# A change to a kernel

A Trainium2 kernel in raw Bass. Each change is traced through the code before it is run; then its result is given, and at the end why.

## The inputs

From the reference program:

~~~python
D_MODEL = 1024
BATCH = 1
SEQ = 512
DEPTH = 2
DEC_BATCH = 8
DEC_SEQ = 8
PAST_LEN = 2048
PAGE_SIZE = 128
N_MIXERS = 2
N_MLA_LAYERS = (DEPTH + N_MIXERS - 1) // N_MIXERS
N_SSM_LAYERS = DEPTH // N_MIXERS
N_HEADS = 16
D_NOPE = 64
D_ROPE = 32
D_V = 64
Q_LORA = 512
KV_LORA = 256
ROPE_THETA = 10000.0
Q_BLOCK = 128
D_IN_MLA = Q_LORA + KV_LORA + D_ROPE
GROUP_SIZE = 16
N_GROUPS = D_MODEL // GROUP_SIZE
STATE_DIM = 64
DT_MIN = 1e-3
DT_MAX = 1e-1
D_FF = 4 * D_MODEL
EPS = 1e-6
kernel_name = "hybrid_mla_s5_decoder_step"
~~~

The reference program's inputs, by name, type and shape:

~~~text
x_prompt: float32 [1, 512, 1024]
x_sample: float32 [8, 8, 1024]
cache_ckv: float32 [1, 160, 128, 256]
cache_kpe: float32 [1, 160, 128, 32]
state_ssm_re: float32 [1, 8, 64, 64]
state_ssm_im: float32 [1, 8, 64, 64]
page_table: int32 [8, 16]
norm_mix: float32 [2, 1024]
norm_mlp: float32 [2, 1024]
norm_final: float32 [1024]
mla_w_in: float32 [1, 1024, 800]
mla_q_norm: float32 [1, 512]
mla_kv_norm: float32 [1, 256]
mla_w_q_up: float32 [1, 512, 1536]
mla_w_kv_up: float32 [1, 256, 2048]
mla_w_o: float32 [1, 1024, 1024]
ssm_a_re: float32 [1, 64, 64]
ssm_a_im: float32 [1, 64, 64]
ssm_log_dt: float32 [1, 64]
ssm_b_re: float32 [1, 64, 64, 16]
ssm_b_im: float32 [1, 64, 64, 16]
ssm_c_re: float32 [1, 64, 16, 64]
ssm_c_im: float32 [1, 64, 16, 64]
ssm_d: float32 [1, 1024]
ssm_w_glu: float32 [1, 1024, 2048]
mlp_w1: float32 [2, 1024, 4096]
mlp_w2: float32 [2, 4096, 1024]
~~~

## The kernel

This version passes the check below. Parts that the changes do not touch are left out, as marked.

~~~python
from contextlib import ExitStack
import math
import concourse.bass as bass
# ... lines 4 to 9 stand in the diff
ds = bass.ds
P = 128
D = 1024
KT = D // P
SEQ, DEC_B, DEC_Q = 512, 8, 8
NS = DEC_B * DEC_Q
N = SEQ + NS
HALF = N // 2
HEADS, NOPE, ROPE, DV = 16, 64, 32, 64
QL_D, KV_D = 512, 256
# ... lines 20 to 22 left out
BLK = SEQ // P
PAGES, PAGE = 16, 128
PAST = PAGES * PAGE
FF = 4 * D
EPS = 1e-6
NEG = -1e30
GROUPS, GS, ST = 64, 16, 64
GP = GROUPS // 2
T = 8
# ... lines 32 to 38 stand in the diff
class Tally:
    def __init__(self, sem):
        self.sem, self.n, self.i, self.stride, self.k = sem, 0, None, 0, 0
    def add(self, k=1):
# ... lines 43 to 56 left out
def build(nc, I, O):
    ctx = ExitStack()
    with ctx:
        def sb(name, shape, dt=F32):
# ... lines 61 to 71 stand in the diff
        ropeq = sb("ropeq", [P, N])
        ropek = sb("ropek", [P, N])
        cmask = sb("cmask", [P, P])
        nmask = sb("nmask", [P, DEC_Q])
        vecs = sb("vecs", [P, VROWS])
        sq = sb("sq", [P, 2, N])
# ... lines 78 to 80 left out
        tmpa = sb("tmpa", [P, 2, N])
# ... lines 82 to 84 left out
        offset = [0]
# ... lines 86 to 106 left out
        offset[0] = mark
        SW = PAST + DEC_Q
        S = view(2 * SW).rearrange("p (a n) -> p a n", a=2)
        PT = view(PAST).rearrange("p (g n) -> p g n", g=PAGES)
        PTN = view(P)
        cT = view(2 * 2 * 256).rearrange("p (a r n) -> p a r n", a=2, r=2)
        kpT = view(2 * 256).rearrange("p (a n) -> p a n", a=2)
# ... lines 114 to 125 stand in the diff
        PW = view(20 * GP).rearrange("p (a q) -> p a q", a=20)
# ... lines 127 to 133 left out
        offset[0] = 0
# ... lines 135 to 138 left out
        offset[0] = 0
        view = in_arena
        U = view(GROUPS * NC).rearrange("p (g c) -> p g c", g=GROUPS)
# ... lines 142 to 148 stand in the diff
        bank23 = ctx.enter_context(nc.psum_tensor("bank23", [P, 2, 512], F32))
        bank45 = ctx.enter_context(nc.psum_tensor("bank45", [P, 2, 512], F32))
        bank6 = ctx.enter_context(nc.psum_tensor("bank6", [P, 512], F32))
        bank7 = ctx.enter_context(nc.psum_tensor("bank7", [P, 512], F32))
        pair = [bank01, bank23]
# ... lines 154 to 160 left out
        x_in = sem("x_in")
# ... lines 162 to 169 stand in the diff
        sq_used = sem("sq_used")
# ... lines 171 to 173 left out
        h_ready = sem("h_ready")
        z_ready = sem("z_ready")
# ... lines 176 to 194 left out
        dt_done, dt_sb, ov_done, ol_sb, olt_done, olt_sb = (
            sem("dt_done"), sem("dt_sb"), sem("ov_done"), sem("ol_sb"), sem("olt_done"), sem("olt_sb"))
        wkvf_in, os_done, os_sb = sem("wkvf_in"), sem("os_done"), sem("os_sb")
# ... lines 198 to 201 left out
        hd_out, u_in, mi_zero, mi_in, bst_in, cs_in, h0_in = (
            sem("hd_out"), sem("u_in"), sem("mi_zero"), sem("mi_in"), sem("bst_in"), sem("cs_in"),
# ... lines 204 to 206 left out
        yc_done, yc_sb, yb_done, yb_sb, g_sb = (sem("yc_done"), sem("yc_sb"), sem("yb_done"),
                                                sem("yb_sb"), sem("g_sb"))
# ... lines 209 to 237 stand in the diff
        w_o = I["mla_w_o"][0].rearrange("(k p) n -> p k n", p=P)
        w_glu = I["ssm_w_glu"][0].rearrange("(k p) n -> p k n", p=P)
        w_up = [I["mlp_w1"][i].rearrange("(k p) n -> p k n", p=P) for i in range(2)]
        w_down = [I["mlp_w2"][i].rearrange("(k p) n -> p k n", p=P) for i in range(2)]
        def col(w, k0, m):
            return w[:, k0:k0 + 8, m * P:(m + 1) * P] if isinstance(m, int) else w[:, k0:k0 + 8, ds(m * P, P)]
        def apart(eng):
            eng.sem_inc(waited, 1)
# ... lines 246 to 253 stand in the diff
            sp.dma_start(cmask[:, :], I["c_cmask"]).then_inc(const_in, 16)
# ... lines 255 to 263 left out
            sp.dma_start(ptab[:, :], I["page_table"].rearrange("a b -> (a b)").rearrange("(o n) -> o n", o=1))\
# ... lines 265 to 276 stand in the diff
            sp.dma_start(nat[0:GP, 2, 0:2], I["ssm_log_dt"][0].rearrange("(q a) -> q a", a=2)).then_inc(s5_in, 16)
            for a, part in enumerate(("re", "im")):
                sp.dma_start(Bn[:, a, :, :], I[f"ssm_b_{part}"][0].rearrange("g p i -> (g p) i")
# ... lines 280 to 285 stand in the diff
                for h in range(2):
                    sp.dma_start(wq[:, :, h, 0:HD], w_qup[:, :, ds(p * (2 * HD) + h * HD, HD)]).then_inc(hw_in, 16)
                for r in range(2):
                    for c in range(2):
                        sp.dma_start(wkv[:, r, c, :, :],
                                     w_kvup[:, r, ds(p * (2 * P), 2 * P)].rearrange("p (h c n) -> p c h n", h=2, c=2)
                                     [:, c]).then_inc(hw_in, 16)
            with sp.Fori(0, PAIRS) as p:
# ... lines 294 to 299 stand in the diff
                    for g in range(PAGES):
                        r = sp.value_load(ptab[0:1, ds(i * (2 * PAGES) + (par * PAGES + g), 1)],
                                          min_val=0, max_val=I["cache_ckv"].shape[1] - 1)
                        sp.dma_start(pages[:, par, g, :], I["cache_ckv"][0][ds(r, 1)].rearrange("o p n -> (o p) n"))\
# ... lines 304 to 336 stand in the diff
                sp.dma_start(h0n[:, 2 * a:2 * a + 2, :],
# ... lines 338 to 340 left out
            for r in range(T):
                sp.dma_start(U[GS * r:GS * r + GS, :, :],
# ... lines 343 to 357 stand in the diff
                apart(pool)
                pool.dma_start(BSTD[:, :, ds(c * QC, QC), :], bstc[:, :, :, :]).then_inc(prep_out, 16)
                pool.wait_ge(ca_ready, c + 1 + CREDIT)
                apart(pool)
# ... lines 362 to 365 left out
                apart(pool)
                pool.dma_start(KD.rearrange("g i n -> i g n")[:, ds(c * (2 * QC), 2 * QC), :],
# ... lines 368 to 373 stand in the diff
                .then_inc(out_sem, 16)
# ... lines 375 to 388 left out
            with pool.Fori(0, DEC_B // 2) as i:
                for par in range(2):
                    pool.wait_ge(sc_done, i * 18 + CREDIT)
                    apart(pool)
# ... lines 393 to 400 stand in the diff
                pool.dma_start(MI[GS * r:GS * r + GS, :, GS * s:P],
                               KD.rearrange("g i n -> i g n")[:, :, 0:P - GS * s]).then_inc(mi_in, 16)
            for k in range(KT):
                pool.wait_ge(h_ready, H_MIX1 + k + 1)
                pool.dma_start(HDR[k * P:(k + 1) * P].rearrange("p s c -> p (s c)"), hT[:, k, :]).then_inc(hd_out, 16)
            pool.wait_ge(f_sb, 2)
            for a, part in enumerate(("re", "im")):
                pool.dma_start(O[f"sample_ssm_{part}"][0].rearrange("b g p -> (b g p)")
                               .rearrange("(t m n) -> m t n", m=P, n=P),
# ... lines 410 to 415 stand in the diff
                rows = P if j < BLK else NS
                pool.dma_start(dst, arena[0:rows, (j % 2) * D:(j % 2) * D + D]).then_inc(y_out[j % 2], 16)
# ... lines 418 to 421 left out
        def _(pe):
# ... lines 423 to 450 left out
            with pe.Fori(0, GP // QC) as c:
# ... lines 452 to 460 left out
                for half in range(2):
                    for q in range(QC):
                        for a in range(2):
                            rows = slice(64 * half, 64 * half + 64)
# ... lines 465 to 468 left out
            def sum_squares(n, q_end):
                pe.wait_ge(sq_used, q_end)
                for a in range(2):
# ... lines 472 to 492 stand in the diff
            pe.wait_ge(h_ready, H_CKV + 2)
# ... lines 494 to 639 left out
            pe.wait_ge(olt_sb, DEC_B + CREDIT)
            pe.wait_ge(wkvf_in, 16)
            for h in range(HEADS):
                for r in range(2):
                    ins = pe.matmul(bank01[64 * (h % 2):64 * (h % 2) + 64, 0, (h // 2) * NS:(h // 2 + 1) * NS],
                                    wkvf[:, r, h * P + NOPE:(h + 1) * P],
# ... lines 646 to 690 stand in the diff
            for a in range(2):
# ... lines 692 to 740 left out
            for k in range(KT):
# ... lines 742 to 761 stand in the diff
                rows = P if j < BLK else NS
                for k in range(KT):
                    if j == 0:
                        pe.wait_ge(h_ready, H_FIN + k + 1)
                    ins = transpose(pair[j % 2][0:rows, k // 4, (k % 4) * P:(k % 4 + 1) * P],
                                    hT[:, k, j * P:j * P + rows])
                ins.then_inc(tile_done, 1)
        @block.scalar
        def _(act):
# ... lines 771 to 806 left out
            with act.Fori(0, GP // QC) as c:
                act.wait_ge(yt_done, c + 1)
                act.wait_ge(prep_left, c + CREDIT)
                copy(bstc.rearrange("p a q n -> p a (q n)"), bank01[:, :, :]).then_inc(yt_sb, 1)
# ... lines 811 to 821 stand in the diff
                copy(halves(cqT[:, m, :] if m < 4 else ckvT[:, m - 4, :]), src).then_inc(tile_free, 1)
            root(1)
            root(2)
            for j in range(BLK):
                act.wait_ge(nat_done, j + 1)
                copy(ckvNat[:, j // 2, j % 2, :], pair[j % 2][:, 0, 0:KV_D])
                copy(kpeNat[:, j, :], pair[j % 2][:, 0, KV_D:KV_D + ROPE]).then_inc(nat_sb, 1)
# ... lines 829 to 871 left out
            with act.Fori(0, DEC_B // 2) as i:
# ... lines 873 to 884 left out
                for par in range(2):
                    act.wait_ge(ov_done, i * 2 + par + CREDIT)
                    for j in range(5):
                        act.wait_ge(dt_done, i * 10 + (par * 5 + j + 1) + CREDIT)
                        bank = [bank6, bank7][j % 2]
                        if j < 4:
                            copy(PT[:, 4 * j:4 * j + 4, :].rearrange("p g n -> p (g n)"), bank[:, :]).then_inc(dt_sb, 1)
                        else:
# ... lines 893 to 919 stand in the diff
                act.wait_ge(xs_done, j + 1)
                src = bank01[:, j % 2, 0:n * 2 * NC].rearrange("p (q a c) -> p q a c", q=n, a=2)
                copy(Z[:, 1:PC, :, 3 * j:3 * j + n].rearrange("p c a q -> p q a c"), src[:, :, :, 0:PC - 1])
                copy(XF[:, :, :, 3 * j:3 * j + n].rearrange("p c a q -> p q a c"), src[:, :, :, PC - 1:NC])\
                    .then_inc(xs_sb, 1)
            def chunk_outputs(k):
                act.wait_ge(yc_done, k + 1)
# ... lines 927 to 934 left out
            copy(tmpa[:, 1, 0:512], bank7[:, :]).then_inc(f_sb, 1)
            copy(sq[0:GP, 0, 0:2 * P], bank6[0:GP, 0:2 * P]).then_inc(f_sb, 1)
            for k in range(KT):
                if k + 1 < KT:
# ... lines 939 to 947 stand in the diff
                    .then_inc(sig_ready, 1)
                act.wait_ge(x_new, m + 1)
# ... lines 950 to 961 stand in the diff
                    .then_inc(tile_free, 1)
        @block.vector
        def _(dve):
            for s in (ql_sb, olt_sb, ca_ready, z_ready):
                dve.sem_inc(s, CREDIT)
# ... lines 967 to 973 left out
            def clear_acc():
                own(dve.memset(acc[:, :], 0.0))
                settle()
            def add_square(n, place):
                dve.wait_ge(sq_ready, n + 1)
                dve.wait_ge(sq_used, n)
                tt(acc[:, :], acc[:, :], sq[:, place, :], ALU.add).then_inc(sq_used, 1)
            def norm(n, width, tiles, src, dst, v, by_token=False):
# ... lines 982 to 986 left out
                for k in range(tiles):
                    out, x, r = dst[:, k, :], src[:, k, :], rstd[:, :]
                    if by_token:
                        out = out.rearrange("p (s c) -> p s c", s=T)
                        x = x.rearrange("p (c s) -> p s c", s=T)
# ... lines 992 to 997 stand in the diff
# ... lines 998 to 1101 left out
                step.leave(GP // QC)
# ... lines 1103 to 1117 stand in the diff
                .then_inc(tile_free, 1)
            settle()
            dve.wait_ge(tile_free, T_B)
# ... lines 1121 to 1170 left out
            with dve.Fori(0, DEC_B // 2) as i:
# ... lines 1172 to 1184 left out
                for par in range(2):
# ... lines 1186 to 1188 left out
                    dve.wait_ge(ov_done, i * 2 + (par + 1) + CREDIT)
# ... lines 1190 to 1192 left out
                    dve.wait_ge(olt_done, i * 2 + (par + 1) + CREDIT)
# ... lines 1194 to 1216 stand in the diff
            dve.tensor_copy(Z[:, PC:NC, :, :].rearrange("p b a q -> p a b q"),
                            bank6[:, :].rearrange("p (a b q) -> p a b q", a=2, b=DEC_B)).then_inc(h0_sb, 1)
# ... lines 1219 to 1253 left out
            for k in range(KT):
                dve.wait_ge(yb_done, k + 1)
                dve.scalar_tensor_tensor(out=halves(hT[:, k, :]), in0=halves(hT[:, k, :]),
                                         scalar=vecs[:, V_D + k:V_D + k + 1], in1=bank45[:, :, 0:HALF],
                                         op0=ALU.mult, op1=ALU.add).then_inc(yb_sb, 1)
# ... lines 1259 to 1264 stand in the diff
                x = xT[:, m, :].rearrange("p (c s) -> p s c", s=T)
# ... lines 1266 to 1273 stand in the diff
        "mla_w_kv_up", "mla_w_o", "ssm_a_re", "ssm_a_im", "ssm_log_dt", "ssm_b_re", "ssm_b_im", "ssm_c_re",
        "ssm_c_im", "ssm_d", "ssm_w_glu", "mlp_w1", "mlp_w2"]
_OUTS = [("y_prompt", (1, SEQ, D)), ("y_sample", (DEC_B, DEC_Q, D)),
# ... lines 1277 to 1282 left out
    half = ROPE // 2
# ... lines 1284 to 1301 left out
    arrays, ins, outs = {}, {}, {}
# ... lines 1303 to 1305 left out
        ins[name] = nc.dram_tensor(f"in_{name}", a.shape, mybir.dt.from_np(a.dtype), kind="ExternalInput").ap()
    for name, shape in _OUTS:
# ... lines 1308 to 1311 left out
~~~

## The check

Each version is built for the chip and then run in the instruction-level simulator with its race detector on. The run must end, and the outputs must be finite and agree with the reference within bounds. A version can fail by a data race, a semaphore race, a deadlock, NaN or inf, wrong values, a read of memory that it has not written, or a refusal by the build. The simulator fills memory that was never written with NaN and refuses most reads of bytes that still belong to an earlier tile.

## Change 1, to the kernel above

~~~diff
--- before.py
+++ after.py
@@ -4,6 +4,7 @@
 from concourse import mybir
 from concourse.alu_op_type import AluOpType as ALU
 F32 = mybir.dt.float32
+F32R = mybir.dt.float32r
 I32 = mybir.dt.int32
 ACT = mybir.ActivationFunctionType
 AX = mybir.AxisListType
@@ -32,7 +33,10 @@
 NC = N // T
 PC = SEQ // T
 QC = 4
-SLOTS = 8
+RAW = 4
+CUT = 2
+HI, LO = 0, 1
+PASSES = ((HI, (HI, LO)), (LO, (HI,)))
 V_MIX, V_MLP, V_FIN, V_Q, V_KV, V_D = 0, 16, 32, 40, 44, 46
 VROWS = 54
 CREDIT = 1
@@ -61,11 +65,16 @@
             return ctx.enter_context(nc.sbuf_tensor(name, shape, dt))
         def sem(name):
             return ctx.enter_context(nc.semaphore(name))
+        def sb_with_parts(name, shape, parts_shape, parts_dt):
+            base = (nc.sbuf_base + 31) // 32 * 32
+            whole = sb(name, shape)
+            return whole, nc.alloc_sbuf_tensor_at(name + "_parts", parts_shape, parts_dt, offset=base)
+        arena, zR = sb_with_parts("arena", [P, 18432], [P, FF // P // 2, 2, N], F32R)
+        side, hR = sb_with_parts("side", [P, 2 * KT * N], [P, KT, 2, N], F32R)
         xT = sb("xT", [P, KT, N])
         hT = sb("hT", [P, KT, N])
-        wring = sb("wring", [P, SLOTS, 8, P])
-        arena = sb("arena", [P, 18432])
-        side = sb("side", [P, 8192])
+        wraw = sb("wraw", [P, RAW, 8, P])
+        wR = sb("wR", [P, CUT, 2, 8, P], F32R)
         yblk = sb("yblk", [P, 2, T, P])
         ident = sb("ident", [P, P])
         ones = sb("ones", [P, P])
@@ -114,12 +123,12 @@
         QLb = view(2 * 256).rearrange("p (a r n) -> p a r n", a=2, r=2)
         QPb = view(2 * P).rearrange("p (a n) -> p a n", a=2)
         OLn = view(256)
-        pages = side[:, :].rearrange("p (a g n) -> p a g n", a=2, g=PAGES)
+        pages = side[:, 0:8192].rearrange("p (a g n) -> p a g n", a=2, g=PAGES)
         kpeN = sq[:, 0, 0:NS]
         kpeNat = sq[:, 1, 0:(BLK + 1) * ROPE].rearrange("p (t n) -> p t n", n=ROPE)
         ckvNat = tmpa[:, :, 0:512].rearrange("p a (t n) -> p a t n", t=2)
-        wkvf = wring[:, 0:4, :, :].rearrange("p a k n -> p (a k n)").rearrange("p (r n) -> p r n", r=2)
-        zT = arena[:, :].rearrange("p (m n) -> p m n", m=FF // P)
+        wkvf = wraw[:, 0:4, :, :].rearrange("p a k n -> p (a k n)").rearrange("p (r n) -> p r n", r=2)
+        hid = sq
         offset[0] = 0
         xnat = view((BLK + 1) * D).rearrange("p (t n) -> p t n", n=D)
         nat = view(30 * P).rearrange("p (a n) -> p a n", a=30)
@@ -142,7 +151,7 @@
         Z = view(NC * 2 * GP).rearrange("p (c a q) -> p c a q", a=2, q=GP)
         XF = view((DEC_B + 1) * 2 * GP).rearrange("p (c a q) -> p c a q", a=2, q=GP)
         BC = view(2 * GP * P).rearrange("p (a q n) -> p a q n", a=2, q=GP)
-        MI = side[:, :].rearrange("p (g n) -> p g n", g=GROUPS)
+        MI = side[:, 0:8192].rearrange("p (g n) -> p g n", g=GROUPS)
         h0n = yblk[:, 0, 0:4, :]
         XG = tmpa[:, 0, :].rearrange("p (a c q) -> p a c q", a=2, q=GP)
         bank01 = ctx.enter_context(nc.psum_tensor("bank01", [P, 2, 512], F32))
@@ -162,8 +171,12 @@
         s5_in = sem("s5_in")
         vec_done = sem("vec_done")
         vec_sb = sem("vec_sb")
-        w_loaded = [sem(f"w_loaded{s}") for s in range(SLOTS)]
-        w_used = [sem(f"w_used{s}") for s in range(SLOTS)]
+        w_loaded = [sem(f"w_loaded{s}") for s in range(RAW)]
+        w_hi = sem("w_hi")
+        w_lo = sem("w_lo")
+        blk_done = sem("blk_done")
+        h_hi, h_lo = sem("h_hi"), sem("h_lo")
+        z_hi, z_lo = sem("z_hi"), sem("z_lo")
         tile_done = sem("tile_done")
         tile_free = sem("tile_free")
         sq_ready = sem("sq_ready")
@@ -209,29 +222,34 @@
         f_ready, f_done, f_sb = sem("f_ready"), sem("f_done"), sem("f_sb")
         out_sem, aprep = sem("out_sem"), sem("aprep")
         y_out = [sem("y_out0"), sem("y_out1")]
-        base_a = [0] * 8
-        base_b = [1] * 7 + [0]
-        base = [b + 1 for b in base_b]
-        stages = {}
-        for name, blocks in (("up0", 32), ("down0", 32), ("glu", 16), ("up1", 32), ("down1", 32)):
-            stages[name] = list(base)
-            base = [b + blocks // 8 for b in base]
+        B_A = 0
+        B_B = B_A + 7
+        B_MLP = [B_B + 8, B_B + 8 + 64 + 16]
+        B_GLU = B_MLP[0] + 64
+        B_END = B_MLP[1] + 64
         T_X, T_A = 0, 8
         T_B = T_A + 7
-        T_UP0 = T_B + 8
-        T_DN0 = T_UP0 + 32
-        T_GLU = T_DN0 + 8
-        T_UP1 = T_GLU + 16
-        T_DN1 = T_UP1 + 32
-        T_OUT = T_DN1 + 8
+        T_MLP = [T_B + 8, T_B + 8 + 48 + 16]
+        T_GLU = T_MLP[0] + 48
+        T_OUT = T_MLP[1] + 48
+        R_A, R_B, R_MLP, R_GLU, R_END = 0, 8, [16, 32], 24, 40
         Q_MIX0, Q_CQ, Q_CKV, Q_MLP0, Q_MIX1, Q_MLP1, Q_FIN, Q_END = 0, 8, 12, 14, 22, 30, 38, 46
         H_MIX0, H_CQ, H_CKV, H_MLP0, H_MIX1, H_MLP1, H_FIN = 0, 8, 12, 14, 22, 30, 38
+        def loads(n, raw):
+            extra = 32 if raw == 6 % RAW else 0
+            if isinstance(n, int):
+                return 16 * (n // RAW + 1) + (extra if n >= 6 else 0)
+            return n * (16 // RAW) + (16 - (16 // RAW) * raw + extra)
         def halves(t):
             return t.rearrange("p (a n) -> p a n", a=2)
         def row(t, m):
             if isinstance(m, int):
                 return t[:, m, :]
             return t[:, ds(m, 1), :].rearrange("p o n -> p (o n)")
+        def part_of(t, m, which):
+            if isinstance(m, int):
+                return t[:, m, which, :]
+            return t[:, ds(m, 1), which, :].rearrange("p o n -> p (o n)")
         w_in = I["mla_w_in"][0].rearrange("(k p) n -> p k n", p=P)
         w_qup = I["mla_w_q_up"][0].rearrange("(k p) n -> p k n", p=P)
         w_kvup = I["mla_w_kv_up"][0].rearrange("(r p) n -> p r n", p=P)
@@ -246,8 +264,11 @@
         block = ctx.enter_context(nc.Block())
         @block.sync
         def _(sp):
-            def load_block(slot, src):
-                sp.dma_start(wring[:, slot, :, :], src).then_inc(w_loaded[slot], 16)
+            def load_block(n, src, slot=None):
+                slot = n % RAW if slot is None else slot
+                sp.wait_ge(w_hi, n - RAW + 1)
+                sp.wait_ge(w_lo, n - RAW + 1)
+                sp.dma_start(wraw[:, slot, :, :], src).then_inc(w_loaded[slot], 16)
             sp.dma_start(ident[:, :], I["c_ident"]).then_inc(const_in, 16)
             sp.dma_start(ropeq[64:128, :], I["c_ropeq"]).then_inc(const_in, 16)
             sp.dma_start(ropek[64:128, :], I["c_ropek"]).then_inc(const_in, 16)
@@ -265,12 +286,8 @@
                 .then_inc(tab_in, 16)
             sp.dma_start(xnat[:, 0:BLK, :], I["x_prompt"][0].rearrange("(t p) n -> p t n", p=P)).then_inc(x_in, 16)
             sp.dma_start(xnat[0:NS, BLK, :], I["x_sample"].rearrange("b q n -> (b q) n")).then_inc(x_in, 16)
-            for m in range(6):
-                load_block(m, col(w_in, 0, m))
-            c0 = QL_D + KV_D
-            sp.dma_start(wring[:, 6, :, 64:96], w_in[:, :, c0:c0 + 32]).then_inc(w_loaded[6], 16)
-            sp.dma_start(wring[:, 6, :, 96:112], w_in[:, :, c0 + 16:c0 + 32]).then_inc(w_loaded[6], 16)
-            sp.dma_start(wring[:, 6, :, 112:128], w_in[:, :, c0:c0 + 16]).then_inc(w_loaded[6], 16)
+            for m in range(4):
+                sp.dma_start(wraw[:, m, :, :], col(w_in, 0, m)).then_inc(w_loaded[m], 16)
             flat = lambda a: a[0].rearrange("g p -> (g p)").rearrange("(q n) -> q n", n=P)
             sp.dma_start(nat[0:GP, 0, :], flat(I["ssm_a_re"])).then_inc(s5_in, 16)
             sp.dma_start(nat[0:GP, 1, :], flat(I["ssm_a_im"])).then_inc(s5_in, 16)
@@ -280,6 +297,14 @@
                              .rearrange("(q n) i -> n q i", n=P)).then_inc(s5_in, 16)
                 sp.dma_start(Cn[:, a, :, :], I[f"ssm_c_{part}"][0].rearrange("g o p -> (g o) p")
                              .rearrange("(t m) p -> m t p", m=P)).then_inc(s5_in, 16)
+            for m in (4, 5):
+                load_block(m, col(w_in, 0, m))
+            sp.wait_ge(w_hi, 3)
+            sp.wait_ge(w_lo, 3)
+            c0 = QL_D + KV_D
+            sp.dma_start(wraw[:, 2, :, 64:96], w_in[:, :, c0:c0 + 32]).then_inc(w_loaded[2], 16)
+            sp.dma_start(wraw[:, 2, :, 96:112], w_in[:, :, c0 + 16:c0 + 32]).then_inc(w_loaded[2], 16)
+            sp.dma_start(wraw[:, 2, :, 112:128], w_in[:, :, c0:c0 + 16]).then_inc(w_loaded[2], 16)
             sp.wait_ge(prep_left, GP // QC + CREDIT)
             sp.wait_ge(tile_free, T_X + 8)
             def pair_weights(p):
@@ -294,6 +319,7 @@
                 sp.wait_ge(uk_done, p + CREDIT)
                 pair_weights(p)
             sp.wait_ge(tab_in, 16)
+            sp.wait_ge(blk_done, B_B)
             with sp.Fori(0, DEC_B // 2) as i:
                 for par in range(2):
                     sp.wait_ge(ov_done, i * 2 + CREDIT)
@@ -304,33 +330,31 @@
                             .then_inc(page_in[par], 16)
                         sp.dma_start(KP[:, par, g, :], I["cache_kpe"][0][ds(r, 1)].rearrange("o p n -> (o p) n"))\
                             .then_inc(page_in[par], 16)
-            sp.wait_ge(tile_done, T_A + 4)
+            sp.wait_ge(w_hi, B_B)
+            sp.wait_ge(w_lo, B_B)
             sp.dma_start(wkvf[:, :, :], w_kvup).then_inc(wkvf_in, 16)
-            sp.wait_ge(tile_done, T_B)
-            for s in range(4, 8):
-                load_block(s, col(w_o, 0, s))
             sp.wait_ge(os_done, 1)
+            for m in range(RAW):
+                sp.dma_start(wraw[:, (B_B + m) % RAW, :, :], col(w_o, 0, m)).then_inc(w_loaded[(B_B + m) % RAW], 16)
+            for m in range(RAW, 8):
+                load_block(B_B + m, col(w_o, 0, m))
+            def load_mlp(i):
+                for half in range(2):
+                    n0 = B_MLP[i] + 32 * half
+                    with sp.Fori(0, 4) as it:
+                        for s in range(4):
+                            load_block(it * 4 + (n0 + s), w_up[i][:, :, ds(it * (4 * P) + (16 * half + s) * P, P)],
+                                       (n0 + s) % RAW)
+                    n0 += 16
+                    with sp.Fori(0, 4) as it:
+                        for s in range(4):
+                            k0 = 16 * half + 8 * (s % 2)
+                            load_block(it * 4 + (n0 + s), w_down[i][:, k0:k0 + 8, ds(it * (2 * P) + (s // 2) * P, P)],
+                                       (n0 + s) % RAW)
+            load_mlp(0)
             for s in range(4):
-                load_block(s, col(w_o, 0, s))
-            def load_up(i, tile0):
-                with sp.Fori(0, 4) as it:
-                    for s in range(8):
-                        sp.wait_ge(tile_done, it * 8 + (tile0 - 8 + s + 1))
-                        load_block(s, col(w_up[i], 0, it * 8 + s))
-            def load_down(i, tile0):
-                for s in range(8):
-                    sp.wait_ge(tile_done, tile0 - 8 + s + 1)
-                    load_block(s, col(w_down[i], 8 * (s % 4), s // 4))
-                with sp.Fori(1, 4) as it:
-                    for s in range(8):
-                        if s % 4 == 3:
-                            sp.wait_ge(tile_done, it * 2 + (tile0 - 2 + s // 4 + 1))
-                        else:
-                            sp.wait_ge(w_used[s], it + 4 * i)
-                        load_block(s, col(w_down[i], 8 * (s % 4), it * 2 + s // 4))
-            load_up(0, T_UP0)
-            load_down(0, T_DN0)
-            sp.wait_ge(tile_done, T_GLU)
+                load_block(B_GLU + s, w_glu[:, :, (s // 2) * P + (s % 2) * D:(s // 2 + 1) * P + (s % 2) * D])
+            sp.wait_ge(blk_done, B_GLU)
             sp.wait_ge(prep_left, GP // QC + CREDIT)
             sp.dma_start(BC[:, :, :, :], BSTD[:, :, :, :]).then_inc(bst_in, 16)
             for a, part in enumerate(("re", "im")):
@@ -343,15 +367,15 @@
                              HDR[:, T - 1 - r, :].rearrange("(g i) c -> i g c", i=GS)).then_inc(u_in, 16)
             sp.wait_ge(xs_done, 11)
             sp.dma_start(BC[:, :, :, :], CSD[:, :, :, :]).then_inc(cs_in, 16)
-            for it in range(2):
-                for s in range(8):
-                    sp.wait_ge(tile_done, T_GLU + s + 1 if it else T_GLU - 1 + s // 4)
-                    load_block(s, w_glu[:, :, (it * 4 + s // 2) * P + (s % 2) * D:(it * 4 + s // 2 + 1) * P + (s % 2) * D])
-            load_up(1, T_UP1)
-            load_down(1, T_DN1)
+            with sp.Fori(1, 4) as it:
+                for s in range(4):
+                    load_block(it * 4 + (B_GLU + s), w_glu[:, :, ds(it * (2 * P) + (s // 2) * P + (s % 2) * D, P)],
+                               (B_GLU + s) % RAW)
+            load_mlp(1)
         @block.gpsimd
         def _(pool):
             pool.sem_inc(prep_left, CREDIT)
+            pool.sem_inc(z_lo, CREDIT)
             pool.memset(ones[:, :], 1.0).then_inc(ones_set, 1)
             with pool.Fori(0, GP // QC) as c:
                 pool.wait_ge(yt_sb, c + 1 + CREDIT)
@@ -368,6 +392,12 @@
                                kdc[0:GS].rearrange("p q a n -> p (q a) n")).then_inc(prep_out, 16)
                 pool.wait_ge(prep_out, c * 64 + 64)
                 pool.sem_inc(prep_left, 1)
+            def rest_of(n0, mask=None):
+                for k in range(KT):
+                    pool.wait_ge(h_hi, n0 + k + 1)
+                    pool.tensor_tensor(hR[:, k, LO, :], hT[:, k, :], hR[:, k, HI, :].bitcast(F32), ALU.subtract)\
+                        .then_inc(h_lo, 1)
+            rest_of(R_A)
             pool.wait_ge(nat_sb, 5)
             pool.dma_start(O["sample_kpe"].rearrange("a b q n -> (a b q) n"), kpeNat[0:NS, BLK, :]).then_inc(out_sem, 16)
             pool.dma_start(O["prompt_kpe"][0, 0].rearrange("(t p) n -> p t n", p=P), kpeNat[:, 0:BLK, :])\
@@ -393,8 +423,21 @@
                     pool.tensor_copy(QLb[:, par, :, :], QL[:, :, ds(i * (2 * P) + par * P, P)]).then_inc(qb_ready, 1)
                     pool.tensor_copy(QPb[0:ROPE, par, :], QPE[0:ROPE, ds(i * (2 * P) + par * P, P)])\
                         .then_inc(qb_ready, 1)
-            pool.wait_ge(ov_done, DEC_B + CREDIT)
-            pool.memset(side[:, :], 0.0).then_inc(mi_zero, 1)
+            rest_of(R_B)
+            def rest_of_hidden(i):
+                for half in range(2):
+                    z0 = 32 * i + 16 * half
+                    with pool.Fori(0, 8) as it:
+                        for s in range(2):
+                            pool.wait_ge(z_hi, it * 2 + (z0 + s + 1))
+                            apart(pool)
+                            m = it * 2 + s
+                            pool.tensor_tensor(part_of(zR, m, LO), hid[:, s, :], part_of(zR, m, HI).bitcast(F32),
+                                               ALU.subtract).then_inc(z_lo, 1)
+            rest_of(R_MLP[0])
+            rest_of_hidden(0)
+            pool.wait_ge(blk_done, B_MLP[0] + 48)
+            pool.memset(MI[:, :, :], 0.0).then_inc(mi_zero, 1)
             pool.wait_ge(mi_zero, 1)
             for r in range(T):
                 s = T - 1 - r
@@ -410,6 +453,9 @@
                                tmpa[:, 1, a * 256:a * 256 + 256].rearrange("p (t n) -> p t n", t=2)).then_inc(out_sem, 16)
                 pool.dma_start(O[f"prompt_ssm_{part}"][0, 0].rearrange("g p -> (g p)").rearrange("(q n) -> q n", n=P),
                                sq[0:GP, 0, a * P:a * P + P]).then_inc(out_sem, 16)
+            rest_of(R_GLU)
+            rest_of(R_MLP[1])
+            rest_of_hidden(1)
             for j in range(BLK + 1):
                 pool.wait_ge(tile_free, T_OUT + j + 1)
                 dst = O["y_prompt"][0, j * P:(j + 1) * P, :] if j < BLK else O["y_sample"].rearrange("b q n -> (b q) n")
@@ -472,21 +518,29 @@
                     ins = pe.matmul(bank45[:, a, 0:HALF], ones[:, :], acc[:, a * HALF:(a + 1) * HALF],
                                     start=True, stop=True)
                 ins.then_inc(ss_done, 1)
+            def block_mm(n, bank, tokens, first, last, s=None, m=slice(0, P)):
+                s = n % CUT if s is None else s
+                pe.wait_ge(w_hi, n + 1)
+                pe.wait_ge(w_lo, n + 1)
+                for k in range(8):
+                    for wp, parts in PASSES:
+                        for xp in parts:
+                            for a in range(2):
+                                ins = pe.matmul(bank[:, a, 0:HALF], wR[:, s, wp, k, :],
+                                                tokens(k, xp)[:, a * HALF:(a + 1) * HALF],
+                                                start=(first and k == 0 and (wp, xp) == (HI, HI)),
+                                                stop=(last and k == 7 and wp == LO))
+                ins.then_inc(blk_done, 1)
+            from_h = lambda k, xp: hR[:, k, xp, :]
             sum_squares(0, Q_CQ)
             for m in range(7):
-                if m == 6:
+                if m == 5:
                     sum_squares(1, Q_CKV)
                 pe.wait_ge(tile_free, T_A + m - 1)
-                bank = pair[(T_A + m) % 2]
-                rows = slice(0, P) if m < 6 else slice(64, P)
-                pe.wait_ge(w_loaded[m], 16 if m < 6 else 48)
-                for k in range(KT):
-                    if m == 0:
-                        pe.wait_ge(h_ready, H_MIX0 + k + 1)
-                    for a in range(2):
-                        ins = pe.matmul(bank[rows, a, 0:HALF], wring[:, m, k, rows], hT[:, k, a * HALF:(a + 1) * HALF],
-                                        start=(k == 0), stop=(k == KT - 1))
-                ins.then_inc(tile_done, 1)
+                if m == 0:
+                    pe.wait_ge(h_hi, R_A + 8)
+                    pe.wait_ge(h_lo, R_A + 8)
+                block_mm(B_A + m, pair[(T_A + m) % 2], from_h, True, True)
             pe.wait_ge(var_ready, 2)
             sum_squares(2, Q_MLP0)
             pe.wait_ge(tile_free, T_B)
@@ -646,45 +700,32 @@
                                     OLT[:, r, :, :].rearrange("p b (q h) -> p b q h", h=HEADS)[:, :, :, h],
                                     start=(r == 0), stop=(r == 1))
             ins.then_inc(os_done, 1)
-            pe.wait_ge(os_sb, 1)
+            pe.wait_ge(h_hi, R_B + 8)
+            pe.wait_ge(h_lo, R_B + 8)
             for m in range(8):
                 pe.wait_ge(tile_free, T_B + m - 1)
-                pe.wait_ge(w_loaded[m], 16 * base_b[m] + 16 + (32 if m == 6 else 0))
-                for k in range(KT):
-                    for a in range(2):
-                        ins = pe.matmul(pair[(T_B + m) % 2][:, a, 0:HALF], wring[:, m, k, :],
-                                        hT[:, k, a * HALF:(a + 1) * HALF], start=(k == 0), stop=(k == KT - 1))
-                ins.then_inc(tile_done, 1)
-            def loaded(s, before):
-                pe.wait_ge(w_loaded[s], before * 16 + (16 + (32 if s == 6 else 0)))
-            def up(i, tile0, b, h0):
-                pe.wait_ge(h_ready, h0 + 8)
-                with pe.Fori(0, 4) as it:
-                    for s in range(8):
-                        pe.wait_ge(tile_free, it * 8 + (tile0 + s - 1))
-                        loaded(s, it + b[s])
-                        for k in range(KT):
-                            for a in range(2):
-                                ins = pe.matmul(pair[(tile0 + s) % 2][:, a, 0:HALF], wring[:, s, k, :],
-                                                hT[:, k, a * HALF:(a + 1) * HALF], start=(k == 0), stop=(k == KT - 1))
-                        ins.then_inc(tile_done, 1)
-            def down(i, tile0, b, z0):
-                with pe.Fori(0, 4) as it:
-                    for j in range(2):
-                        pe.wait_ge(tile_free, it * 2 + (tile0 + j - 1))
-                        for c in range(4):
-                            s = 4 * j + c
-                            loaded(s, it + b[s])
-                            pe.wait_ge(z_ready, z0 + 8 * c + 8 + CREDIT)
-                            for k in range(8):
-                                for a in range(2):
-                                    ins = pe.matmul(pair[(tile0 + j) % 2][:, a, 0:HALF], wring[:, s, k, :],
-                                                    zT[:, 8 * c + k, a * HALF:(a + 1) * HALF],
-                                                    start=(c == 0 and k == 0), stop=(c == 3 and k == 7))
-                            ins.then_inc(w_used[s], 1) if c < 3 else ins.then_inc(tile_done, 1)
+                block_mm(B_B + m, pair[(T_B + m) % 2], from_h, True, True)
+            def mlp(i):
+                pe.wait_ge(h_hi, R_MLP[i] + 8)
+                pe.wait_ge(h_lo, R_MLP[i] + 8)
+                for half in range(2):
+                    n0, t0, z0 = B_MLP[i] + 32 * half, T_MLP[i] + 24 * half, 32 * i + 16 * half
+                    with pe.Fori(0, 4) as it:
+                        for s in range(4):
+                            pe.wait_ge(tile_free, it * 4 + (t0 + s - 1))
+                            block_mm(it * 4 + (n0 + s), pair[(t0 + s) % 2], from_h, True, True, (n0 + s) % CUT)
+                    pe.wait_ge(z_lo, z0 + 16 + CREDIT)
+                    pe.wait_ge(z_hi, z0 + 16)
+                    n0, t0 = n0 + 16, t0 + 16
+                    with pe.Fori(0, 4) as it:
+                        for s in range(4):
+                            if s % 2 == 0:
+                                pe.wait_ge(tile_free, it * 2 + (t0 + s // 2 - 1))
+                            block_mm(it * 4 + (n0 + s), pair[(t0 + s // 2) % 2],
+                                     lambda k, xp, c=s % 2: zR[:, 8 * c + k, xp, :],
+                                     s % 2 == 0, s % 2 == 1, (n0 + s) % CUT)
             sum_squares(3, Q_MIX1)
-            up(0, T_UP0, stages["up0"], H_MLP0)
-            down(0, T_DN0, stages["down0"], 0)
+            mlp(0)
             sum_squares(4, Q_MLP1)
             pe.wait_ge(h0_in, 32)
             pe.wait_ge(tile_free, T_GLU)
@@ -742,20 +783,14 @@
                 if k + 1 < KT:
                     chunk_outputs(k + 1)
                 outputs_by_channel(k)
-            b = stages["glu"]
-            pe.wait_ge(g_sb, KT)
-            with pe.Fori(0, 2) as it:
-                for s in range(8):
-                    pe.wait_ge(tile_free, it * 8 + (T_GLU + s - 1))
-                    loaded(s, it + b[s])
-                    for k in range(KT):
-                        for a in range(2):
-                            ins = pe.matmul(pair[(T_GLU + s) % 2][:, a, 0:HALF], wring[:, s, k, :],
-                                            hT[:, k, a * HALF:(a + 1) * HALF], start=(k == 0), stop=(k == KT - 1))
-                    ins.then_inc(tile_done, 1)
+            pe.wait_ge(h_hi, R_GLU + 8)
+            pe.wait_ge(h_lo, R_GLU + 8)
+            with pe.Fori(0, 4) as it:
+                for s in range(4):
+                    pe.wait_ge(tile_free, it * 4 + (T_GLU + s - 1))
+                    block_mm(it * 4 + (B_GLU + s), pair[(T_GLU + s) % 2], from_h, True, True, (B_GLU + s) % CUT)
             sum_squares(5, Q_FIN)
-            up(1, T_UP1, stages["up1"], H_MLP1)
-            down(1, T_DN1, stages["down1"], 32)
+            mlp(1)
             sum_squares(6, Q_END)
             for j in range(BLK + 1):
                 pe.wait_ge(tile_free, T_OUT + j - 1)
@@ -811,11 +846,26 @@
                 act.wait_ge(kd_done, c + 1 + CREDIT)
                 copy(kdc[0:GS, :, 0, :], bank23[0:GS, 0, :].rearrange("p (q n) -> p q n", q=QC))
                 copy(kdc[0:GS, :, 1, :], bank23[0:GS, 1, :].rearrange("p (q n) -> p q n", q=QC)).then_inc(kd_sb, 1)
+            def cut_block(n, raw=None, place=None):
+                raw = n % RAW if raw is None else raw
+                place = n % CUT if place is None else place
+                q = n // RAW if isinstance(n, int) else None
+                act.wait_ge(w_loaded[raw], loads(n, raw))
+                if not (isinstance(n, int) and n < CUT):
+                    act.wait_ge(blk_done, n - CUT + 1)
+                act.activation(wR[:, place, HI, :, :], wraw[:, raw, :, :], ACT.Copy).then_inc(w_hi, 1)
+            def cut_tokens(n0, ready, r0):
+                for k in range(KT):
+                    act.wait_ge(ready, r0 + k + 1 if r0 is not None else 1)
+                    act.activation(hR[:, k, HI, :], hT[:, k, :], ACT.Copy).then_inc(h_hi, 1)
             root(0)
             act.wait_ge(prep_left, GP // QC + CREDIT)
+            cut_tokens(R_A, h_ready, H_MIX0)
+            cut_block(0)
             for m in range(6):
                 n = Q_CQ + m
-                act.wait_ge(tile_done, T_A + m + 1)
+                cut_block(m + 1)
+                act.wait_ge(blk_done, B_A + m + 1)
                 act.wait_ge(sq_used, n - 1)
                 src = pair[(T_A + m) % 2][:, :, 0:HALF]
                 act.activation(halves(sq[:, n % 2, :]), src, ACT.Square).then_inc(sq_ready, 1)
@@ -893,27 +943,47 @@
                             copy(PTN[0:DEC_Q, :], bank[0:DEC_Q, 0:P]).then_inc(dt_sb, 1)
             act.wait_ge(os_done, 1)
             copy(hT[:, :, SEQ:N], bank01[:, 0, :].rearrange("p (k n) -> p k n", k=KT)).then_inc(os_sb, 1)
-            def squares(tile0, q0, count, signal=None, signal0=0):
-                done, d0 = (tile_free, tile0) if signal is None else (signal, signal0)
-                with act.Fori(0, count // 2) as it:
-                    for j in range(2):
-                        act.wait_ge(done, it * 2 + (d0 + j + 1))
-                        act.wait_ge(sq_used, it * 2 + (q0 + j - 1))
-                        act.activation(sq[:, j, :], row(xT, it * 2 + j), ACT.Square).then_inc(sq_ready, 1)
-            def relus(tile0, z0):
-                with act.Fori(0, 4) as it:
-                    for s in range(8):
-                        act.wait_ge(tile_done, it * 8 + (tile0 + s + 1))
-                        if z0 or s >= 2:
-                            act.wait_ge(z_ready, it * 8 + (z0 + s - 1) + CREDIT)
-                        else:
-                            act.wait_ge(z_ready, it * 8 + CREDIT)
-                        act.activation(halves(tmpa[:, s % 2, :]), pair[(tile0 + s) % 2][:, :, 0:HALF], ACT.Relu)\
-                            .then_inc(tile_free, 1)
-            squares(T_B, Q_MLP0, 8)
+            def mlp(i):
+                for half in range(2):
+                    n0, t0, z0 = B_MLP[i] + 32 * half, T_MLP[i] + 24 * half, 32 * i + 16 * half
+                    with act.Fori(0, 4) as it:
+                        for s in range(4):
+                            n = it * 4 + (n0 + s)
+                            cut_block(n + 1, (n0 + s + 1) % RAW, (n0 + s + 1) % CUT)
+                            act.wait_ge(blk_done, n + 1)
+                            act.wait_ge(z_ready, it * 4 + max(z0 + s - 1, 0) + CREDIT)
+                            act.activation(halves(tmpa[:, s % 2, :]), pair[(t0 + s) % 2][:, :, 0:HALF], ACT.Relu)\
+                                .then_inc(tile_free, 1)
+                            act.wait_ge(z_ready, it * 4 + (z0 + s + 1 + CREDIT))
+                            act.activation(part_of(zR, it * 4 + s, HI), hid[:, s % 2, :], ACT.Copy).then_inc(z_hi, 1)
+                    n0, t0 = n0 + 16, t0 + 16
+                    q0 = (Q_MIX1, Q_FIN)[i]
+                    def down(it):
+                        for j in range(2):
+                            for c in range(2):
+                                n = it * 4 + (n0 + 2 * j + c)
+                                if isinstance(n, int) and n + 1 == B_END:
+                                    continue
+                                cut_block(n + 1, (n0 + 2 * j + c + 1) % RAW, (n0 + 2 * j + c + 1) % CUT)
+                            if half == 1:
+                                act.wait_ge(tile_free, it * 2 + (t0 + j + 1))
+                                act.wait_ge(sq_used, it * 2 + (q0 + j - 1))
+                                act.activation(sq[:, j, :], row(xT, it * 2 + j), ACT.Square).then_inc(sq_ready, 1)
+                    final = (i, half) == (1, 1)
+                    with act.Fori(0, 4 - final) as it:
+                        down(it)
+                    if final:
+                        down(3)
+            cut_tokens(R_B, os_sb, None)
+            cut_block(B_B)
+            for m in range(KT):
+                cut_block(B_B + m + 1)
+                act.wait_ge(tile_free, T_B + m + 1)
+                act.wait_ge(sq_used, Q_MLP0 + m - 1)
+                act.activation(sq[:, m % 2, :], xT[:, m, :], ACT.Square).then_inc(sq_ready, 1)
             root(3)
-            relus(T_UP0, 0)
-            squares(T_DN0, Q_MIX1, 8)
+            cut_tokens(R_MLP[0], h_ready, H_MLP0)
+            mlp(0)
             root(4)
             for j in range(11):
                 n = min(3, GP - 3 * j)
@@ -939,9 +1009,13 @@
                     chunk_outputs(k + 1)
                 act.wait_ge(yb_sb, k + 1)
                 act.activation(hT[:, k, :], hT[:, k, :], ACT.Gelu_apprx_tanh).then_inc(g_sb, 1)
+            act.wait_ge(yc_done, KT)
+            cut_tokens(R_GLU, g_sb, 0)
             act.wait_ge(out_sem, 16 * 9)
             for m in range(KT):
-                act.wait_ge(tile_done, T_GLU + 2 * m + 2)
+                cut_block(B_GLU + 2 * m + 1)
+                cut_block(B_GLU + 2 * m + 2)
+                act.wait_ge(blk_done, B_GLU + 2 * m + 2)
                 if m >= 2:
                     act.wait_ge(x_new, m - 1)
                 act.activation(halves(tmpa[:, m % 2, :]), pair[(T_GLU + 1) % 2][:, :, 0:HALF], ACT.Sigmoid)\
@@ -950,12 +1024,12 @@
                 act.wait_ge(sq_used, Q_MLP1 + m - 1)
                 act.activation(sq[:, m % 2, :], xT[:, m, :], ACT.Square).then_inc(sq_ready, 1)
             root(5)
-            relus(T_UP1, 32)
-            squares(T_DN1, Q_FIN, 8)
+            cut_tokens(R_MLP[1], h_ready, H_MLP1)
+            mlp(1)
             root(6)
             for j in range(BLK + 1):
                 rows = P if j < BLK else NS
-                act.wait_ge(tile_done, T_OUT + j + 1)
+                act.wait_ge(tile_done, 8 + j + 1)
                 if j >= 2:
                     act.wait_ge(y_out[j % 2], 16 * (j // 2))
                 copy(arena[0:rows, (j % 2) * D:(j % 2 + 1) * D].rearrange("p (a n) -> p a n", a=2), pair[j % 2][0:rows, :, :])\
@@ -992,6 +1066,12 @@
                         r = r.rearrange("p (c s) -> p s c", s=T)
                     dve.scalar_tensor_tensor(out=out, in0=x, scalar=vecs[:, v + k:v + k + 1], in1=r,
                                              op0=ALU.mult, op1=ALU.mult).then_inc(h_ready, 1)
+            def cut_rest(n, raw=None, place=None):
+                raw = n % RAW if raw is None else raw
+                place = n % CUT if place is None else place
+                dve.wait_ge(w_hi, n + 1)
+                tt(wR[:, place, LO, :, :], wraw[:, raw, :, :], wR[:, place, HI, :, :].bitcast(F32), ALU.subtract)\
+                    .then_inc(w_lo, 1)
             clear_acc()
             for k in range(KT):
                 add_square(k, k % 2)
@@ -1103,15 +1183,18 @@
             norm(0, D, KT, xT, hT, V_MIX)
             own(dve.memset(acc[:, :], 0.0))
             settle()
+            cut_rest(0)
             for m in range(4):
+                cut_rest(m + 1)
                 add_square(Q_CQ + m, m % 2)
             dve.wait_ge(ss_done, 2)
             own(dve.memset(acc[:, :], 0.0))
             settle()
             for m in range(2):
+                cut_rest(5 + m)
                 add_square(Q_CKV + m, m % 2)
             norm(1, QL_D, 4, cqT, cqT, V_Q)
-            dve.wait_ge(tile_done, T_B)
+            dve.wait_ge(blk_done, B_B)
             bank = pair[(T_A + 6) % 2]
             own(tt(halves(tmpa[64:96, 0, :]), bank[64:96, :, 0:HALF], halves(ropek[64:96, :]), ALU.mult))
             tt(halves(tmpa[64:96, 1, :]), bank[96:128, :, 0:HALF], halves(ropek[96:128, :]), ALU.mult)\
@@ -1194,23 +1277,48 @@
                     dve.tensor_copy(OLT[:, :, ds(i * 2 + par, 1), :].rearrange("p r o n -> p r (o n)"),
                                     bank23[:, 1, 0:256].rearrange("p (r n) -> p r n", r=2)).then_inc(olt_sb, 1)
                 step.leave(DEC_B // 2)
-            def residual(tile0, q0):
-                clear_acc()
-                with dve.Fori(0, 4) as it:
-                    for j in range(2):
-                        dve.wait_ge(tile_done, it * 2 + (tile0 + j + 1))
-                        x = row(xT, it * 2 + j)
-                        tt(halves(x), halves(x), pair[(tile0 + j) % 2][:, :, 0:HALF], ALU.add).then_inc(tile_free, 1)
-                        add_square(it * 2 + (q0 + j), j)
-            def hidden(tile0, z0):
-                with dve.Fori(0, 4) as it:
-                    for s in range(8):
-                        dve.wait_ge(tile_free, it * 8 + (tile0 + s + 1))
-                        tt(row(zT, it * 8 + s), tmpa[:, s % 2, :], tmpa[:, s % 2, :], ALU.mult).then_inc(z_ready, 1)
-            residual(T_B, Q_MLP0)
+            def residual(m, j):
+                x = row(xT, m)
+                tt(halves(x), halves(x), pair[j][:, :, 0:HALF], ALU.add).then_inc(tile_free, 1)
+            def mlp(i):
+                for half in range(2):
+                    n0, t0, z0 = B_MLP[i] + 32 * half, T_MLP[i] + 24 * half, 32 * i + 16 * half
+                    with dve.Fori(0, 4) as it:
+                        for s in range(4):
+                            n = it * 4 + (n0 + s)
+                            cut_rest(n + 1, (n0 + s + 1) % RAW, (n0 + s + 1) % CUT)
+                            dve.wait_ge(tile_free, it * 4 + (t0 + s + 1))
+                            dve.wait_ge(z_lo, it * 4 + max(z0 + s - 1, 0) + CREDIT)
+                            tt(hid[:, s % 2, :], tmpa[:, s % 2, :], tmpa[:, s % 2, :], ALU.mult).then_inc(z_ready, 1)
+                    n0, t0 = n0 + 16, t0 + 16
+                    q0 = (Q_MIX1, Q_FIN)[i]
+                    if half == 1:
+                        clear_acc()
+                    def down(it):
+                        for j in range(2):
+                            for c in range(2):
+                                n = it * 4 + (n0 + 2 * j + c)
+                                if isinstance(n, int) and n + 1 == B_END:
+                                    continue
+                                cut_rest(n + 1, (n0 + 2 * j + c + 1) % RAW, (n0 + 2 * j + c + 1) % CUT)
+                            dve.wait_ge(blk_done, it * 4 + (n0 + 2 * j + 2))
+                            residual(it * 2 + j, (t0 + j) % 2)
+                            if half == 1:
+                                add_square(it * 2 + (q0 + j), j)
+                    final = (i, half) == (1, 1)
+                    with dve.Fori(0, 4 - final) as it:
+                        down(it)
+                    if final:
+                        down(3)
+            clear_acc()
+            cut_rest(B_B)
+            for m in range(KT):
+                cut_rest(B_B + m + 1)
+                dve.wait_ge(blk_done, B_B + m + 1)
+                residual(m, (T_B + m) % 2)
+                add_square(Q_MLP0 + m, m % 2)
             norm(3, D, KT, xT, hT, V_MLP)
-            hidden(T_UP0, 0)
-            residual(T_DN0, Q_MIX1)
+            mlp(0)
             norm(4, D, KT, xT, hT, V_MIX + 8, by_token=True)
             own(dve.memset(Z[:, 0, :, :], 0.0))
             dve.wait_ge(h0_done, 1)
@@ -1259,6 +1367,8 @@
             clear_acc()
             for m in range(KT):
                 g = tmpa[:, m % 2, :]
+                cut_rest(B_GLU + 2 * m + 1)
+                cut_rest(B_GLU + 2 * m + 2)
                 dve.wait_ge(sig_ready, m + 1)
                 tt(halves(g), halves(g), pair[T_GLU % 2][:, :, 0:HALF], ALU.mult).then_inc(tile_free, 2)
                 dve.wait_ge(tile_free, T_GLU + 2 * m + 2)
@@ -1266,8 +1376,7 @@
                 tt(x, x, g.rearrange("p (s c) -> p s c", s=T), ALU.add).then_inc(x_new, 1)
                 add_square(Q_MLP1 + m, m % 2)
             norm(5, D, KT, xT, hT, V_MLP + 8)
-            hidden(T_UP1, 32)
-            residual(T_DN1, Q_FIN)
+            mlp(1)
             norm(6, D, KT, xT, hT, V_FIN)
 _INS = ["x_prompt", "x_sample", "cache_ckv", "cache_kpe", "state_ssm_re", "state_ssm_im", "page_table",
         "norm_mix", "norm_mlp", "norm_final", "mla_w_in", "mla_q_norm", "mla_kv_norm", "mla_w_q_up",
~~~

### Trace

1. Hunks in order.
- `F32R`; `RAW = 4`, `CUT = 2`, `PASSES` replace `SLOTS`.
- `sb_with_parts` aliases `arena` with `zR` [P,16,2,N] and `side` with `hR` [P,8,2,N], both F32R; `wring` gives way to `wraw` and `wR`.
- `pages`, `MI` and `wkvf` are re-viewed; `hid = sq`.
- New semaphores `w_hi`, `w_lo`, `blk_done`, `h_hi`, `h_lo`, `z_hi`, `z_lo`; new constants and `loads`.
- SP: `load_block` waits for cuts; loops for `load_mlp` and GLU.
- Pool: `rest_of`, `rest_of_hidden`, moved `MI` memset.
- PE: `block_mm`, three passes per block. ACT: `cut_block`, `cut_tokens`, `mlp`. DVE: `cut_rest`, `mlp`.

2. Space. N = 576. Arena is 18432·4 = 73728 B; `zR` is 16·2·576·4 = 73728 B, equal. Side is 9216·4 = 36864 B, and `hR` is 8·2·576·4 = 36864 B, equal. Side grows 4096 B. `wring` was 8·1024·4 = 32768 B; `wraw` 16384 plus `wR` 2·2·1024·4 = 16384 is the same. Net growth is 4 KiB per partition; the total cannot be formed because declarations are left out.

3. Block numbering. B_A = 0, B_B = 7, B_MLP = [15, 95], B_GLU = 79, B_END = 159. The first MLP has 64 blocks, 15..78; GLU has 16, 79..94; the second has 95..158. T_A = 8, T_B = 15, T_MLP = [23, 87], T_GLU = 71, T_OUT = 135. The MLP frees 16+8+16+8 = 48 tiles: 23+48 = 71, +16 = 87, +48 = 135. All agree.

4. `loads`. Raw 2 receives block 2, then block 6 as three DMAs (48). For n = 6: 16·2+32 = 64 = 16+48. For n = 7: raw 3, 32, with `extra` zero since raw is not 2. For n = 10: 16·3+32 = 80, right. Symbolic n = 16 in raw 0: 16·4+16 = 80; integer form 16·5 = 80. For n = 18 in raw 2: 72+(16−8)... with raw 2 the constant is 16−4·2+32 = 40, so 72+40 = 112; integer form 16·5+32 = 112. Agreed.

5. Does `wkvf` disturb the counts? It writes `wraw[:, 0:4]` on `wkvf_in`, after `w_hi` and `w_lo` reach 7, so every raw block up to 6 has been cut. The first w_o loads wait `os_done`, after PE read `wkvf`. They go to slots (7+m)%4 = 3, 0, 1, 2, counted in order. Each raw semaphore has at most one block's loads in flight, because the next block's load waits for the cuts that wait for this one.

6. Block 6's loads wait `w_hi >= 3`: block 2 cut. Its columns 0..63 of slot 2 still hold block 2's data, so the whole-slot cut reads written bytes. `block_mm` then uses all 128 stationary columns, and the extra rows of the bank are finite and unread: DVE reads rows 64..127.

7. Phase A order. ACT: `cut_tokens`, `cut_block(0)`, then for m = 0, `cut_block(1)` with n < CUT, no wait. m = 1 cuts block 2 with `blk_done >= 1`. m = 5 cuts block 6 with `blk_done >= 5`. DVE waits `w_hi >= n+1`; LO's reuse of the place is covered transitively, since ACT waited `blk_done` before that HI increment. SP's loads of 4 and 5 come after s5 loads, and need `w_hi` and `w_lo` of 1 and 2, met by ACT and DVE in m = 0.

8. Does DVE stall in phase A? `cut_rest(0)`, then m = 0: `cut_rest(1)`, `add_square(Q_CQ)`; ACT m = 0 squares after `blk_done >= 1`, which needs `w_lo >= 1`. PE's m = 0 needs `h_lo >= 8` from Pool's `rest_of(R_A)`. Then the Q_CKV pass: DVE waits `ss_done >= 2`; `sum_squares(1, Q_CKV)` is now at m == 5, where `sq_used >= 12` follows from blocks 0..3. DVE has cut block 4 in its m = 3 trip, so PE can issue blocks 4 and then the sum. Previously the sum came at m == 6; DVE now needs `ss_done` before `cut_rest(5)`, which PE's block 5 awaits, so the earlier place is needed and given. ACT's m = 4 squares wait `sq_used >= 11`. ACT m = 4 cuts block 5 before `blk_done >= 5`. No cycle.

9. Could phase A's aliasing race? `hR` lies on `side`, whose 8192 prefix is `pages`. Page loads wait `blk_done >= B_B` = 7, after PE's last read of `hR`; Pool's reads of HI precede `h_lo = 8`, which PE waited for. But ACT `cut_tokens(R_B)` writes `hR` after decode; it waits `os_sb >= 1`, set after `os_done`, itself after the last `olt_sb`, following the pages' consumers. `hT` for R_B includes prompt columns written earlier. DVE's earlier use of `arena` in preparation precedes `norm(0)`; `zR` is unused until the MLP.

10. Tokens at `R_MLP[0]`: ACT overwrites `hR` once `h_ready >= H_MLP0 + k + 1`. DVE's `norm(3)` follows residual over every block of w_o, which waits `blk_done`, so PE has finished with `hR`. Pool's `rest_of(R_B)` finished before PE began. `norm(3)` rewrites `hT`, read by Pool in `rest_of(R_B)`: ordered via `h_lo`, PE, `blk_done`, DVE. The cumulative counts 0, 8, 16, 24, 32 match five Pool calls in the same order.

11. ACT/DVE/PE in w_o: ACT `cut_block(7)`, then m: cut 8+m, then `tile_free >= 15+m+1`. At m = 7 it cuts block 15, the first `w_up`, requiring `load_mlp(0)`'s first load: `w_hi, w_lo >= 12`, available. At m = 1, cut 9 waits `blk_done >= 8`, met once PE runs block 7. PE for block 7 waits `tile_free >= T_B − 1` = 14.

12. Who frees phase A's tiles? ACT's six m's give 14, then DVE's `ropek` use frees to 15, which DVE waits as T_B. Consistent.

13. MLP up, half 0, i = 0. n = 15+4it+s; ACT cuts n+1, waits `blk_done >= n+1`, waits `z_ready >= max(s−1,0)+4it+1`, Relu into `tmpa[s%2]`; then `z_ready >= 4it+s+2`, the DVE square of the same tile (with CREDIT). It writes HI of `zR` from `hid`. DVE writes `hid[s%2]` after `z_lo >= 4it+max(s−1,0)+1`. At it = 1, s = 0: real index 4 wants Pool's subtract of index 2, a credit-inclusive 4; the formula gives 4+max(−1,0)+1 = 5, demanding index 3. Stricter, still reachable: DVE at index 4 waits for Pool's index 3, which waits only ACT's HI of 3. ACT for index 4 cannot need index 4 before that. ACT's HI read of `hid` precedes Pool's through `z_hi`.

14. Half 1, i = 0, z0 = 16. At s = 0, max(15,0)+1 = 16 means 15 squares done: fine. ACT writes `zR` again at index 0. Half 0's down must have ended on PE: ACT reached `blk_done >= n+1` for a later up block. PE is in order, so this covers it. Pool's LO write waits `z_hi` from there.

15. `sq` is both `hid` and the squares' target. In half 1 down, ACT writes `sq[:, j]` after `tile_free >= t0+j+1`, where DVE freed it after `blk_done` of two down blocks, which PE ran after `z_lo >= z0+16+CREDIT`. So Pool's reads are over. The opposite way: Square at Q_MLP0 is consumed by DVE before `norm(3)` and before `hid` is written. Closed on DVE's own queue by `sq_used`, awaited by PE's sum, whose result `norm(3)` needs.

16. Down on DVE: `cut_rest(n+1)` twice, then `blk_done >= it·4+n0+2j+2`. ACT's cut n+1 waits `blk_done >= n`; PE's block n needs the cut of n made earlier. For c = 1, `cut_rest(n+1)` needs `blk_done` of one block fewer. No cycle. PE waits `tile_free >= it·2+t0+s//2−1`, two tiles back. At the last down trip of MLP 0, block 79 (GLU) is cut; SP loads four GLU blocks before `blk_done >= B_GLU`, so block 79 is available.

17. Is the GLU phase's place ring safe? After MLP 0, `blk_done` = 79. `MI`'s memset waits `B_MLP[0]+48` = 63, the end of half 1's up, hence the last `hR` read. `BC` and others over `arena` wait `blk_done >= 79`. U, Z, XF also lie on `arena`; DVE's memset of `Z` follows its final residual wait 79, and Pool's last `z_lo` was awaited by PE. `cut_tokens(R_GLU)` writes `hR` over `MI`: it waits `yc_done >= 8`, and `g_sb >= k+1`. Are `MI` reads complete at `yc_done`? The deciding matmul lines are left out; the name and the added wait fit the chunk outputs that use `MI`.

18. GLU: ACT at m = 0 cuts 80 and 81. Cut 81 waits `blk_done >= 80`; DVE cuts both before `sig_ready`. PE block 80 needs cut 80, and `tile_free >= T_GLU`. At m, `blk_done >= 79+2m+2`. m = 7 cuts 94 and 95, the latter the first of MLP 1. PE block 81 wants `tile_free >= 72`, from DVE's increment of 2; available. SP's GLU loop waits for cuts four back; fine.

19. MLP 1 over `zR`: GLU's `hT` and S5's arena users are finished by then; `xT` is separate. Final down skips 159 and `down(3)` is unrolled: n = 155..158, the integer `loads` path with raw matching n%4. Output copies over arena follow `tile_done >= 8+j+1`; removed increments leave T_X's 8, then 5 outputs. PE's transpose waits `h_ready`, after all MLP reads.

20. Operand legality: matmuls are F32R by F32R into 512-column-or-less banks (288). ACT writes F32R HI and DVE/Pool write F32R LO from F32 inputs through `bitcast(F32)`. LO·LO is dropped. `start` only for (HI, HI) at k = 0, once per bank; `stop` covers only the LO pass at k = 7, the last one. Accuracy rests on HI rounding; the Trainium skill does not say how many bits float32r keeps. Pool touches only SBUF.

21. Pool ordering: `rest_of` reads partitions its own lanes wrote elsewhere by other engines, behind `h_hi`. `rest_of(R_A)` sits before the decode work and after the prep loop; its `h_hi` comes from ACT after its own prep loop. `rest_of(R_B)` follows the Pool decode loop. The second `rest_of_hidden` precedes outputs. No inversion appears. `root` and `step.leave` lines are partly left out.

22. Weighing: no certain fault was found. The riskiest new access is ACT's HI write into `hR` over bytes of `MI`, closed on the printed page by `act.wait_ge(yc_done, KT)`. Next is `zR` reuse between halves, closed by `act.wait_ge(blk_done, n + 1)` with PE's order. Residual risk lies in unseen declarations, space and float32r rules. The forecast is a pass.

Verdict before the run: it passes the check (chance of passing: 69 in 100).

### Result

The version failed with a semaphore race.

~~~text
SemaphoreRace: Activation (I-6797) increments semaphore 119:tile_free from 47 to 48 and is not ordered after PE (I-4007)'s wait for it >= 47, which can be met by DVE (I-8389) (incremented it to 47) and also by this update: on hardware the wait may pass after either.
~~~

## Trying a fix

PE's wait for `tile_free` >= 47 stands before tile 48, in half 1 of the first `mlp`; that tile reuses the bank of tile 46. Half 0 starts at `T_MLP[0]` = 23: ACT's 16 Relus raise the count to 39 and DVE's 8 residuals to 47. ACT's first Relu of half 1 raises it from 47 to 48, but waits only for `blk_done` >= 48 and `z_ready`. Neither follows DVE's residual on tile 46, since PE began tile 47 at `tile_free` >= 46. The halved ACT loop set this off. ACT's increment must come after DVE's 47. One wait for `t0` before ACT's up loop supplies that and also covers the same handover at 111 in the second `mlp`; DVE's handovers already wait for ACT's last count.

~~~diff
--- before.py
+++ after.py
@@ -947,4 +947,5 @@
                 for half in range(2):
                     n0, t0, z0 = B_MLP[i] + 32 * half, T_MLP[i] + 24 * half, 32 * i + 16 * half
+                    act.wait_ge(tile_free, t0)
                     with act.Fori(0, 4) as it:
                         for s in range(4):
~~~

ACT's 48 now follows DVE's 47, so PE's wait cannot be met by the wrong increment. The wait adds no cycle: DVE's last residual needs `blk_done` >= 47, and blocks through 46 are already cut, as is ACT's part of block 47. At 23 and 87 the count is already reached. No space or count changes. The remaining risk is a later fault in S5, GLU or the numerics that the first one hid. Chance of passing: 71 in 100.

The patched version passed the check.

The passing run confirms that ACT's `wait_ge(tile_free, t0)` cures the race and brings no deadlock; the patched version was not run on a chip. Ordering ACT's 48 after PE's wait for 47 would also have been enough. The patch gives up the overlap of ACT's cut of block 48 and its first Relu of half 1 with DVE's last residual of half 0. Moving `down`'s `tile_free` wait out of `if half == 1` would also do. "DVE's handovers already wait for ACT's last count" holds in `mlp`; before `T_B`, DVE waits for `blk_done`, and likely for `root(1)`.

## Why change 1 failed

The rule comes from the message: where increments of two engines could each bring a semaphore to a waited value, the later one must be ordered after the wait or after the increments that the wait counts. In the older kernel `squares(...)` made ACT wait for the residuals before the next `relus`. In the changed first-half `down`, ACT waits on no `tile_free`.

On a chip, not run, the bank itself was likely safe even without the patch. Block 48 overwrites `pair[0]`, which the residual reads, but `block_mm` also waits `w_lo >= 49`. That count comes from `cut_rest(48)`, queued on DVE after the residual, and the Trainium skill's TensorE page gives VectorE a strict FIFO queue.

The trace in hindsight. Steps 14 and 16 say nothing false about this handover, but both passed over the fault. Step 14 crossed from the first half to the second for the `z_ready` wait and `zR`, not for `tile_free`; step 16 checked that PE's `tile_free` waits would be met ("PE waits ... two tiles back") and never asked which engine's increments could meet them. `tile_free` is raised by ACT in the up loop and by DVE in `down`, so each change of owner needed an ordering check. Going through the handover at `t0 = 47` by hand would have shown it. Step 22's "no certain fault was found" rested on progress and buffer checks, and the forecast of a pass was false. The bank `pair[0]` at this handover was not visited either; `w_lo` likely covers it. Step 21's phrase on Pool partitions "its own lanes wrote elsewhere by other engines" is muddled: ACT wrote `hR` HI, and `h_hi` orders that. Of the steps that decide the counts, 3 and 4 hold.

To carry over. When two engines take turns incrementing one counting semaphore, check at each handover that the next engine's first increment is ordered after the previous engine's last, or else after every wait that does not count that first increment, not merely that the waits can be met.
